# Two-layer network with pooling, expert lookup, gated linear and sparse attention

A Trainium2 kernel in raw Bass, and a series of changes to it. Each change is traced through the code, then its result is given.

The kernel programs each engine by hand: SP streams weights through a ring of four slots, PE forms numbered matmul groups that rotate over four PSUM banks, and ACT or DVE evacuates each group. `group_full` tells a reader that a group is in its bank, and `freed[ACT_]` and `freed[DVE_]` count the groups that each reader has taken, with `TAKEN` holding the count at which a given group is done. Pool gathers expert rows and loads late tables, while most intermediate tiles share one SBUF tensor, `arena`, in successive phases. Further semaphores such as `normed`, `added`, `c_pos` and `late` order the accesses that are not covered by the group counts.

## The inputs

The reference program's inputs, by name, type and shape:

~~~text
x: float32 [1, 256, 1024]
g_mix: float32 [1, 1024]
w_in: float32 [1, 1024, 4096]
pool_group_w: float32 [1, 4, 128, 128]
pool_scale: float32 [1, 512]
conv_w: float32 [1, 3, 512]
w_branch_pool: float32 [1, 512, 1024]
w_branch_conv: float32 [1, 512, 1024]
w_out: float32 [1, 1024, 1024]
g_ffn: float32 [1, 1024]
w_q: float32 [1, 1024, 2048]
sub_keys: float32 [1, 8, 2, 128, 128]
expert_u: float32 [1, 16384, 1024]
expert_v: float32 [1, 16384, 1024]
g_final: float32 [1024]
mem_2: float32 [1, 256, 1024]
norm_mix_2: float32 [2, 1024]
norm_mem_2: float32 [2, 1024]
w_mem_kv_2: float32 [2, 1024, 512]
w_out_2: float32 [2, 1024, 1024]
norm_ffn_2: float32 [2, 1024]
w_up_2: float32 [2, 1024, 5632]
conv_w_2: float32 [2, 3, 5632]
conv_b_2: float32 [2, 5632]
w_down_2: float32 [2, 2816, 1024]
gla_w_in_2: float32 [1, 1024, 2576]
gla_w_gate_up_2: float32 [1, 16, 384]
gla_b_gate_2: float32 [1, 384]
gla_out_norm_2: float32 [1, 192]
nsa_w_in_2: float32 [1, 1024, 1060]
kv_norm_2: float32 [1024]
w_kv_shared_2: float32 [1024, 1536]
cmp_pos_2: float32 [2, 32, 64]
cmp_w1_2: float32 [2, 2048, 128]
cmp_b1_2: float32 [2, 128]
cmp_w2_2: float32 [2, 128, 64]
cmp_b2_2: float32 [2, 64]
rel_bias_2: float32 [32, 12]
final_norm_2: float32 [1024]
~~~

## The kernel

This version passes the check below. Parts that the changes do not touch are left out, as marked.

~~~python
import concourse.bass as bass
from concourse import mybir
from contextlib import ExitStack
S = 256
D = 1024
KT = D // 128
TT = S // 128
HEADS, TOPK, NKEYS = 8, 16, 128
UNITS = TT * HEADS
NBUF = 8
RING = 4
SLOT = 24 * 128
FT = 2816 // 128
GH, DK, DV = 4, 96, 192
LEVELS = 9
NC = (S - 32) // 16 + 1
EPS = 1e-6
ACT_, DVE_ = "act", "dve"
STREAM = [("win", 16, 2048), ("mix", 4, 2048), ("wout", 4, 2048), ("wq", 8, 2048), ("keys", 1, 2048),
          ("memkv", 4, 2048), ("gla96", 8, 1536), ("glamq", 1, 2048), ("glalr", 1, 128), ("glav", 2, 3072),
          ("wout0", 4, 2560), ("ffn0", FT, 3072), ("kv", 6, 2048), ("nsaq", 3, 2048), ("nsamq", 1, 2048), ("nsagl", 1, 288),
          ("wout1", 4, 2048), ("ffn1", FT, 3072)]
SLOT0 = {}
_n = 0
for _name, _c, _w in STREAM:
    SLOT0[_name] = _n
    _n += _c
GROUPS = [("bias", 2, ACT_), ("mean_x", 1, DVE_), ("win", 16, ACT_), ("poolmap", 2, ACT_), ("mix", 8, DVE_),
          ("wout", 4, DVE_), ("mean_ffn", 1, DVE_), ("mean_mem", 1, DVE_), ("wq", 8, ACT_), ("scores", 8, ACT_), ("memkv", 4, ACT_),
          ("peer_back", 4, DVE_), ("mean_fin", 1, DVE_), ("mean_mix0", 1, DVE_), ("gla_in", 14, ACT_),
          ("gla_gate", 2, ACT_), ("gla_pair", 2 * LEVELS - 1, DVE_), ("gla_ms", 2, DVE_), ("wout0", 4, DVE_),
          ("mean_f0", 1, DVE_), ("ffn0", FT, DVE_), ("mean_kv", 1, DVE_), ("flip", 6, ACT_), ("kv", 6, ACT_), ("nsaq", 3, ACT_),
          ("cmp_hid", 2, ACT_), ("nsamq", 1, ACT_), ("cmp_out", 1, DVE_), ("nsagl", 1, ACT_), ("cmp_s", 2 * TT, DVE_),
          ("cmp_pT", 6, ACT_),
          ("wout1", 4, DVE_), ("mean_f1", 1, DVE_), ("ffn1", FT, DVE_), ("mean_out", 1, DVE_)]
GROUP0, TAKER, TAKEN = {}, [], []
for _name, _c, _e in GROUPS:
    GROUP0[_name] = len(TAKER)
    for _ in range(_c):
        TAKER.append(_e)
        TAKEN.append(TAKER.count(_e))
USED = []
# ... lines 43 to 56 left out
PRM = {}
# ... lines 58 to 64 left out
PRM_W = _n
CST = {}
# ... lines 67 to 70 left out
CST_W = _n
class Steps:
    def __init__(self, eng, sem):
        self.eng, self.sem, self.n, self.at = eng, sem, 0, None
    def __call__(self, ins):
        ins.then_inc(self.sem, 1)
        self.n += 1
    def join(self):
        self.eng.wait_ge(self.sem, self.n if self.at is None else self.at + (self.n - self.n0))
    def body(self, i, first, each):
        self.n0, self.each = self.n, each
        self.at = (i - first) * each + self.n
    def left(self, iterations):
        assert self.n - self.n0 == self.each, (self.n - self.n0, self.each)
        self.n = self.n0 + iterations * self.each
        self.at = None
def program(nc, a, out):
    f32, u32, bf16 = mybir.dt.float32, mybir.dt.uint32, mybir.dt.bfloat16
    ALU, ACT, AX = mybir.AluOpType, mybir.ActivationFunctionType, mybir.AxisListType
    X = AX.X
    ctx = ExitStack()
    with ctx:
        def sb(name, shape, dt=f32):
            return ctx.enter_context(nc.sbuf_tensor(name, shape, dt))
        def sem(name):
            return ctx.enter_context(nc.semaphore(name))
        wring = sb("wring", [128, RING, SLOT])
        xT = sb("xT", [128, KT, S])
        hT = sb("hT", [128, KT, S])
        cst = sb("cst", [128, CST_W])
        prm = sb("prm", [128, PRM_W])
        memk = sb("memk", [128, 2, 2, S])
        memv = sb("memv", [128, 2, TT, 256])
        zero = sb("zero", [128, 512], bf16)
        eps = sb("eps", [128, 1])
        AW = 31900
        arena = sb("arena", [128, AW])
        free = {"at": 0}
        def phase(at=0):
            free["at"] = at
        def take(*shape, rows=128):
            n = 1
            for d in shape:
                n *= d
            o = free["at"]
            free["at"] += n
            assert free["at"] <= AW, free["at"]
            v = arena[0:rows, o:o + n]
            if len(shape) == 2:
                v = v.rearrange("p (a b) -> p a b", b=shape[1])
            if len(shape) == 3:
                v = v.rearrange("p (a b c) -> p a b c", b=shape[1], c=shape[2])
            if len(shape) == 4:
                v = v.rearrange("p (a b c d) -> p a b c d", b=shape[1], c=shape[2], d=shape[3])
            return v
        def C(name, w, rows=128):
            return cst[0:rows, CST[name]:CST[name] + w]
        def P(name, i=0, w=1, rows=128):
            return prm[0:rows, PRM[name] + i:PRM[name] + i + w]
# ... lines 130 to 150 left out
        G = take(NBUF, 2 * D)
# ... lines 152 to 211 left out
        kvc = take(2, 2, S)
        ksw = take(2, 2, S)
        vsw = take(2, TT, 256)
        nq = take(6, S)
        nmq = take(2, S)
        ngl = take(TT, 36)
        kcT = take(2, NC)
        vc = take(256, rows=NC)
        hid = take(2, 60)
        cE = take(TT, 12 * NC)
        cm = take(TT, 12)
        csum = take(TT, 12)
        cr = take(TT, 12)
        gcmp = take(TT, 12)
        nm = take(2, 2)
        ns = take(2, 2)
        nr = take(2, 2)
        tpos = take(2, 32, 30)
        w1_at = free["at"]
        w1 = take(2, 32, 128)
        phase(w1_at)
        pcT = take(TT, 12, 128, rows=NC)
        naT = take(6, S)
        moT1 = take(2, S)
        nE = take(2, 2, S)
        nP = take(2, 4, 128)
        bank = [ctx.enter_context(nc.psum_tensor(f"bank{b}", [128, 512], f32)) for b in range(4)]
        wide = ctx.enter_context(nc.psum_tensor("wide", [128, 4, 512], f32))
        x_in = sem("x_in")
# ... lines 241 to 258 left out
        dots, gelu, wts, diags, v_used = sem("dots"), sem("gelu"), sem("wts"), sem("diags"), sem("v_used")
        peer_sum, peer_out = sem("peer_sum"), sem("peer_out")
        onehot_in, bias_dram = sem("onehot_in"), sem("bias_dram")
        g_turn, g_l, g_cs, g_dif, g_exp, g_qk, g_done, g_sq, g_out = [sem(n) for n in (
            "gla_pairs_used", "gate_logs", "gate_sums", "gla_to_middle", "gla_decay", "gla_decayed", "gla_summed", "gla_squared", "gla_out")]
        a_s, a_m, a_e, a_p, a_t, a_c, a_o, a_done = [sem(n) for n in (
            "att_scores", "att_max", "att_exp", "att_probs", "att_turned", "att_probsT", "att_sum", "att_out")]
        f_lin, f_conv, f_silu, f_hid, f_down, f_sum = [sem(n) for n in (
            "ffn_lin", "ffn_conv", "ffn_silu", "ffn_hidden", "ffn_down", "ffn_summed")]
        c_pos, c_hid, c_kv, c_e, c_x, c_p = [sem(n) for n in (
            "cmp_windows", "cmp_hidden", "cmp_kv", "cmp_shifted", "cmp_exp", "cmp_probs")]
        stored = sem("stored")
        JOBS = [(0, "mem", h, 1) for h in range(4)]
        JOBS += [(1, "mem", h, 1) for h in range(4)]
        JOBS += [(1, "nsa", h, tt) for tt in range(TT) for h in range(12)]
        JOBS0, JOBS1, JOBS2 = range(0, 4), range(4, 8), range(8, len(JOBS))
        def job_bufs(layer):
            return (attE, attP, attm, atts, attr, moT, gmq) if layer == 0 else (nE, nP, nm, ns, nr, moT1, nmq)
        block = ctx.enter_context(nc.Block())
        @block.sync
        def _(sp):
            sp.dma_start(xT[:], a["xT"]).then_inc(x_in, 16)
            sp.dma_start(cst[:], a["cst"]).then_inc(loaded, 16)
            sp.dma_start(prm[:], a["prm"]).then_inc(loaded, 16)
            for name, slots, width in STREAM:
                n0 = SLOT0[name]
                def load(slot, s, more=0):
                    if n0 + s >= RING:
                        kind, count = USED[n0 + s - RING]
                        sp.wait_ge(group_full if kind == "group" else f_down, more + count)
                    sp.dma_start(wring[:, (n0 + s) % RING, 0:width], a[name][slot]).then_inc(w_full[(n0 + s) % RING], 16)
                rounds = (slots - RING) // RING if slots >= 3 * RING else 0
                for s in range(RING if rounds else 0):
                    load(s, s)
                if name == "win":
                    sp.dma_start(memT, a["memT"]).then_inc(more_in, 16)
                    sp.dma_start(invcnt, a["invcnt"]).then_inc(more_in, 16)
                if rounds:
                    with sp.Fori(0, rounds) as i:
                        for s in range(RING, 2 * RING):
                            load(i * RING + s, s, i * RING)
                for s in range(RING * (rounds + 1) if rounds else 0, slots):
                    load(s, s)
            for n in range(4):
                sp.wait_ge(normed, 8 * 10 + 2 * n + 2)
                sp.dma_start(out[:, 2 * n:2 * n + 2, :], hT[:, 2 * n:2 * n + 2, :]).then_inc(stored, 16)
            sp.wait_ge(stored, 64)
        @block.gpsimd
        def _(pool):
            def gather(par, u, first):
                pool.wait_ge(idx_ready, u + 1)
                pool.sem_inc(fence["pool"])
                for s in range(TOPK):
                    b = s % NBUF
                    if not (first and s < NBUF):
                        pool.wait_ge(v_used, 16 * u + (s - NBUF + 1))
                        pool.sem_inc(fence["pool"])
                    pool.indirect_dma_start(out=G[:, b, :], out_offset=None, in_=a["uv"],
                                            in_offset=bass.IndirectOffsetOnAxis(ap=idx[par][:, s:s + 1], axis=0),
                                            bounds_check=NKEYS * NKEYS - 1, oob_is_err=True).then_inc(g_full[b], 16)
            rows = a["rows"].tensor
            pool.dma_start(onehots, a["onehot"]).then_inc(onehot_in, 16)
            pool.wait_ge(freed[ACT_], 2)
            pool.dma_start(a["rows"], tb).then_inc(bias_dram, 16)
            pool.wait_ge(bias_dram, 16)
            pool.wait_ge(normed, 32)
            gather(0, 0, True)
            gather(1, 1, False)
            with pool.Fori(1, UNITS // 2) as i:
                gather(0, 2 * i, False)
                gather(1, 2 * i + 1, False)
            pool.wait_ge(normed, 40)
            pool.dma_start(reset, a["reset"]).then_inc(late, 16)
            pool.dma_start(lvmask, a["lvmask"]).then_inc(late, 16)
            for n in range(LEVELS - 1):
                m = 1 << n
                pool.wait_ge(g_cs, 1 if m <= 8 else 2)
                if n >= 3:
                    pool.wait_ge(g_qk, n - 1)
                c = cs[0 if m <= 8 else 1].rearrange("p h (c j) -> p (h c) j", j=2 * m)
                nc.gpsimd.tensor_tensor(dec[n % 3].rearrange("p h (c j) -> p (h c) j", j=2 * m), c,
                                        c[:, :, m - 1:m].broadcast_to([DK, GH * S // (2 * m), 2 * m]), ALU.subtract)\
                    .then_inc(g_dif, 1)
            pool.wait_ge(added, 12)
            pool.dma_start(w1, a["w1"]).then_inc(late, 16)
            pool.dma_start(hank, bass.AP(rows, 512, [[1, 128], [896, 12], [1, S]])).then_inc(late, 16)
            pool.dma_start(biasC, bass.AP(rows, 0, [[16, NC], [896, 12], [1, S]])).then_inc(late, 16)
        @block.scalar
        def _(act):
            steps = Steps(act, sact)
            def copy(o, i, scale=1.0, func=ACT.Copy, bias=None):
                kw = {"bias": bias} if bias is not None else {}
                return nc.scalar.activation(o, i, func, scale=scale, **kw)
            def full(stage, i=0):
                act.wait_ge(group_full, GROUP0[stage] + i + 1)
                return bank[(GROUP0[stage] + i) % 4]
            def halves(b, rows=128):
                return b[0:rows, :].rearrange("p (a t) -> p a t", a=2)
            def square(o, i, wait, at):
                for n in range(4):
                    act.wait_ge(wait, at[n])
                    copy(o[:, 2 * n:2 * n + 2, :], i[:, 2 * n:2 * n + 2, :], func=ACT.Square).then_inc(squared, 1)
            def root(stage, i=0, rows=128, n=S):
                b = full(stage, i)[0:rows, 0:n]
                copy(b, b, func=ACT.Sqrt, bias=eps[0:rows]).then_inc(rooted, 1)
            square(sq, xT, x_in, [16] * 4)
            for i in range(2):
                n = 512 if i == 0 else 384
                copy(tb[:, 512 * i:512 * i + n], full("bias", i)[0:12, 0:n])\
                    .then_inc(freed[ACT_], 1)
            act.wait_ge(zeroed, 6)
            root("mean_x")
            square(sqm, memT, more_in, [32] * 4)
            for i in range(8):
                b = full("win", i)
                if i == 0:
                    act.wait_ge(zeroed, 4)
                dst = zp[0][:, 2 * i:2 * i + 2, 16:16 + S] if i < 2 else zc[:, 2 * i - 4:2 * i - 2, :]
                copy(dst, halves(b)).then_inc(freed[ACT_], 1)
            with act.Fori(2, 4) as i:
                for s in range(4):
                    act.wait_ge(group_full, i * 4 + (GROUP0["win"] + s + 1))
                    copy(zg[:, bass.ds(i * 8 + (2 * s - 16), 2), :], halves(bank[(GROUP0["win"] + s) % 4]),
                         func=ACT.Sigmoid).then_inc(freed[ACT_], 1)
            for i in range(2):
                b = full("poolmap", i)
                for j in range(2):
                    ins = copy(poolT[:, 2 * i + j, :], b[:, j * S:(j + 1) * S], scale=P("pool_scale", 2 * i + j))
                ins.then_inc(freed[ACT_], 1)
            square(sq, xT, added, [1, 2, 3, 4])
            root("mean_ffn")
            root("mean_mem")
            for i in range(8):
                copy(qTa[:, 2 * i:2 * i + 2, :], halves(full("wq", i))).then_inc(freed[ACT_], 1)
            for i in range(8):
                copy(scores[:, 2 * i:2 * i + 2, :], halves(full("scores", i))).then_inc(freed[ACT_], 1)
            act.wait_ge(freed[ACT_], TAKEN[GROUP0["poolmap"] + 1] + 16)
            copy(sc[0], scores[:, 0, :].rearrange("p (a b) -> p a b", a=2)).then_inc(sc_ready, 1)
            for l in range(2):
                copy(memk[:, l], halves(full("memkv", 2 * l))).then_inc(freed[ACT_], 1)
                copy(memv[:, l], halves(full("memkv", 2 * l + 1))).then_inc(freed[ACT_], 1)
            def unit(par, u, first, last):
                if not last:
                    act.wait_ge(idx_ready, u + 1)
                    nxt = scores[:, u + 1, :] if isinstance(u, int) else scores[:, bass.ds(u + 1, 1), :].rearrange(
                        "p o n -> p (o n)")
                    copy(sc[1 - par].rearrange("p a b -> p (a b)"), nxt).then_inc(sc_ready, 1)
                act.wait_ge(fs_ready, u + 1)
                nc.scalar.activation(gexp[par], fs[par], ACT.Exp, bias=negm[par],
                                     accum_out=gsum[par]).then_inc(gexp_ready, 1)
                for q in range(4):
                    act.wait_ge(dots, u * 16 + (4 * q + 4))
                    copy(act4[q % 2], dot[par][:, 4 * q:4 * q + 4], func=ACT.Gelu).then_inc(gelu, 1)
                    act.wait_ge(wts, u * 4 + (q + 1))
                    if not (first and q < 2):
                        act.wait_ge(v_used, u * 16 + (4 * q - 4))
                    for e in range(4):
                        ins = copy(diag[:, q % 2, e, :], ident, scale=wv[par][:, 4 * q + e:4 * q + e + 1])
# ... lines 417 to 496 left out
            def attend(jobs):
                expo(jobs[0])
                expo(jobs[1])
                for J in jobs:
                    outs(J)
                    if J + 2 in jobs:
                        expo(J + 2)
            act.wait_ge(g_out, 1)
            attend(JOBS0)
            def ffn(stage, layer):
                steps.join()
                g0, k0 = GROUP0[stage], layer * FT
                def lin(j, k):
                    act.wait_ge(group_full, j + (g0 + 1))
                    if not isinstance(j, int) or j >= 2 or layer:
                        act.wait_ge(f_hid, j + (k0 - 1))
                    b = bank[(g0 + k) % 4]
                    wcol = PRM["ffn_w"] + layer * 132
                    bcol = PRM["ffn_b"] + layer * 44
                    for c in range(2):
                        if isinstance(j, int):
                            o = c * FT + j
                            w2_, b_ = prm[:, wcol + 3 * o + 2:wcol + 3 * o + 3], prm[:, bcol + o:bcol + o + 1]
                        else:
                            w2_ = prm[:, bass.ds(j * 3 + (wcol + 3 * c * FT + 2), 1)]
                            b_ = prm[:, bass.ds(j + (bcol + c * FT), 1)]
                        ins = copy(fy[:, k % 2, c, :], b[:, c * S:(c + 1) * S], func=ACT.Identity, scale=w2_, bias=b_)
                    ins.then_inc(f_lin, 1)
                def silu(j, k):
                    act.wait_ge(f_conv, j + (k0 + 1))
                    copy(fsa[:, k % 2, :], fy[:, k % 2, 0, :], func=ACT.Silu).then_inc(f_silu, 1)
                for j in range(2):
                    lin(j, j)
                    silu(j, j)
                with act.Fori(0, (FT - 2) // 4) as i:
                    for s in range(4):
                        lin(i * 4 + (s + 2), s + 2)
                        silu(i * 4 + (s + 2), s + 2)
# ... lines 535 to 538 left out
            root("mean_kv")
            for n in range(6):
                copy(biasT[:, 2 * n:2 * n + 2, :], halves(full("flip", n))).then_inc(freed[ACT_], 1)
            for i in range(6):
                b = halves(full("kv", i))
                dst = kvc[:, i] if i < 2 else ksw[:, i - 2] if i < 4 else vsw[:, i - 4]
                copy(dst, b).then_inc(freed[ACT_], 1)
            for i in range(3):
                copy(nq[:, 2 * i:2 * i + 2, :], halves(full("nsaq", i)), scale=0.125).then_inc(freed[ACT_], 1)
            for base in range(2):
                b = full("cmp_hid", base)
                for kind in range(2):
                    ins = copy(hid[:, kind, 30 * base:30 * base + 30], b[:, 30 * kind:30 * kind + 30], func=ACT.Silu,
                               bias=P("cmp_b1", kind))
                ins.then_inc(freed[ACT_], 1)
            copy(nmq, halves(full("nsamq")), scale=0.125).then_inc(freed[ACT_], 1)
            copy(ngl, full("nsagl")[:, 0:72].rearrange("p (t g) -> p t g", t=TT), func=ACT.Sigmoid).then_inc(freed[ACT_], 1)
            for t in range(TT):
                act.wait_ge(c_e, 2 * t + 2)
                copy(cE[:, t, :], cE[:, t, :], func=ACT.Exp).then_inc(c_x, 1)
            attend(JOBS1)
            for n in range(6):
                t, c = divmod(n, 3)
                copy(pcT[:, t, 4 * c:4 * c + 4, :], full("cmp_pT", n)[0:NC, :].rearrange("p (h q) -> p h q", h=4))\
# ... lines 563 to 570 left out
        def _(dve):
            steps = Steps(dve, sdve)
            V = nc.vector
            def full(stage, i=0):
                dve.wait_ge(group_full, GROUP0[stage] + i + 1)
                return bank[(GROUP0[stage] + i) % 4]
            def halves(b, rows=128):
                return b[0:rows, :].rearrange("p (a t) -> p a t", a=2)
            def norm(stage, src, outs):
                b = full(stage)
                norm.n += 1
                dve.wait_ge(rooted, norm.n)
                steps(V.reciprocal(b[:, 0:S], b[:, 0:S]))
                steps.join()
                for dst, gain, col in outs:
                    for k in range(KT):
                        V.scalar_tensor_tensor(out=dst[:, k, :], in0=src[:, k, :], scalar=P(gain, col + k), in1=b[:, 0:S],
                                               op0=ALU.mult, op1=ALU.mult).then_inc(normed, 1)
                dve.drain().then_inc(freed[DVE_], 1)
            norm.n = 0
            V.memset(zero[:], 0.0).then_inc(zeroed, 1)
# ... lines 592 to 594 left out
            V.memset(eps[:], EPS).then_inc(zeroed, 1)
            dve.wait_ge(x_in, 16)
            dve.wait_ge(loaded, 32)
            norm("mean_x", xT, [(hT, "g_mix", 0)])
            dve.wait_ge(freed[ACT_], TAKEN[GROUP0["win"] + 1])
            dve.wait_ge(zeroed, 5)
            dve.wait_ge(more_in, 32)
            src = zp[0]
            for g in range(4):
                dst = zp[1 + g % 2]
                sh = 1 << g
                steps(V.tensor_tensor(dst[:, g:4, 16:16 + S], src[:, g:4, 16:16 + S], src[:, g:4, 16 - sh:16 - sh + S], ALU.add))
                steps.join()
                steps(V.tensor_tensor(pooled[:, g, :], dst[:, g, 16:16 + S], invcnt[:, g, :], ALU.mult))
                steps.join()
                src = dst
            V.tensor_tensor(pooled, pooled, zp[0][:, :, 16:16 + S], ALU.subtract).then_inc(pool_done, 1)
            dve.wait_ge(freed[ACT_], TAKEN[GROUP0["win"] + 7])
            steps(V.tensor_tensor(cu[:, :, 2:2 + S], zc[:, 0:4, :], zc[:, 8:12, :], ALU.mult))
            steps.join()
            for t in range(4):
                steps(V.tensor_scalar(cy[:, t, :], cu[:, t, 2:2 + S], P("conv_w", 3 * t + 2), None, ALU.mult))
            steps.join()
            for tap in (1, 0):
                for t in range(4):
                    steps(V.scalar_tensor_tensor(out=cy[:, t, :], in0=cu[:, t, tap:tap + S], scalar=P("conv_w", 3 * t + tap),
                                                 in1=cy[:, t, :], op0=ALU.mult, op1=ALU.add))
                steps.join()
            V.tensor_tensor(convT, cy, zc[:, 4:8, :], ALU.mult).then_inc(conv_done, 1)
            dve.wait_ge(freed[ACT_], TAKEN[GROUP0["poolmap"] + 1])
            dve.wait_ge(conv_done, 1)
            for m in range(KT):
                b = full("mix", m)
                if m >= 2:
                    dve.wait_ge(mixed, m - 1)
                V.tensor_tensor(mixtmp[:, m % 2], halves(b), zg.rearrange("p (g k) t -> p g k t", g=2)[:, :, m, :],
                                ALU.mult).then_inc(freed[DVE_], 1)
                dve.wait_ge(freed[DVE_], TAKEN[GROUP0["mix"] + m])
                V.tensor_tensor(mT[:, m, :], mixtmp[:, m % 2, 0, :], mixtmp[:, m % 2, 1, :], ALU.add).then_inc(mixed, 1)
            def add_groups(stage):
                for i in range(4):
                    b = full(stage, i)
                    V.tensor_tensor(xT[:, 2 * i:2 * i + 2, :], halves(b), xT[:, 2 * i:2 * i + 2, :], ALU.add)\
                        .then_inc(added, 1)
                    add_groups.n += 1
                    dve.drain().then_inc(freed[DVE_], 1)
            add_groups.n = 0
            add_groups("wout")
            norm("mean_ffn", xT, [(hT, "g_ffn", 0)])
            norm("mean_mem", memT, [(memn[0], "norm_mem", 0), (memn[1], "norm_mem", 8)])
            def join():
                steps.join()
                dve.sem_inc(fence["dve"])
            def topk16(vals, ixs, src, work, n):
                for p in range(n):
                    steps(V.max(vals[p][:, 0:8], src[p]))
# ... lines 651 to 690 left out
            SELECT = 2 + 4 + 2 + 2 + 2 + 1 + 2 + 1 + 1 + 2 + 2 + 2 + 1
# ... lines 692 to 708 left out
            WEIGH = 2
            def keep_sum(tt):
                dve.wait_ge(peer_sum, tt + 1)
                steps(V.tensor_copy(peer_o[:, tt, 0:512], bank[0][:]))
                steps.join()
                V.tensor_copy(peer_o[:, tt, 512:1024], bank[1][:]).then_inc(peer_out, 1)
# ... lines 715 to 750 left out
            def decayed(n):
                if n >= 2:
                    dve.wait_ge(group_full, GROUP0["gla_pair"] + 2 * n)
                dve.wait_ge(g_exp, n + 1)
                V.tensor_tensor(qe[n % 2], gq, dec[n % 3], ALU.mult)
                V.tensor_tensor(ke[n % 2], gk, dec[n % 3], ALU.mult).then_inc(g_qk, 1)
# ... lines 757 to 818 left out
            def attend(jobs):
                maxi(jobs[0])
                maxi(jobs[1])
                probs(jobs[0])
                for J in jobs:
                    if J + 1 in jobs:
                        probs(J + 1)
                    if J + 2 in jobs:
                        maxi(J + 2)
# ... lines 828 to 830 left out
            def ffn(stage, layer):
                g0, k0 = GROUP0[stage], layer * FT
                d0 = TAKEN[g0] - 1
                wcol = PRM["ffn_w"] + layer * 132
                def tile(j, k):
                    dve.wait_ge(f_lin, j + (k0 + 1))
                    b = bank[(g0 + k) % 4]
                    for tap in (1, 0):
                        sh = 2 - tap
                        for c in range(2):
                            if isinstance(j, int):
                                o = wcol + 3 * (c * FT + j) + tap
                                w_ = prm[:, o:o + 1]
                            else:
                                w_ = prm[:, bass.ds(j * 3 + (wcol + 3 * c * FT + tap), 1)]
                            ins = V.scalar_tensor_tensor(out=fy[:, k % 2, c, sh:S], in0=b[:, c * S:c * S + S - sh], scalar=w_,
                                                         in1=fy[:, k % 2, c, sh:S], op0=ALU.mult, op1=ALU.add)
                            if tap == 0 and c == 0:
                                ins.then_inc(f_conv, 1)
                            elif tap == 0 and c == 1:
                                ins.then_inc(freed[DVE_], 1)
                            else:
                                steps(ins)
                        if tap:
                            steps.join()
                    dve.wait_ge(f_silu, j + (k0 + 1))
                    dve.wait_ge(freed[DVE_], j + (d0 + 1))
                    if not isinstance(j, int) or j >= 2 or layer:
                        dve.wait_ge(f_down, j + (k0 - 1))
                    V.tensor_tensor(fh[:, k % 2, :], fsa[:, k % 2, :], fy[:, k % 2, 1, :], ALU.mult).then_inc(f_hid, 1)
                for j in range(2):
                    tile(j, j)
                with dve.Fori(0, (FT - 2) // 4) as i:
                    steps.body(i, 0, 8)
                    for s in range(4):
                        tile(i * 4 + (s + 2), s + 2)
                    steps.left((FT - 2) // 4)
                dve.wait_ge(f_sum, layer + 1)
                for n in range(4):
                    V.tensor_tensor(xT[:, 2 * n:2 * n + 2, :], wide[:, n, :].rearrange("p (a t) -> p a t", a=2),
                                    xT[:, 2 * n:2 * n + 2, :], ALU.add).then_inc(added, 1)
                add_groups.n += 4
                dve.wait_ge(added, add_groups.n)
            ffn("ffn0", 0)
            norm("mean_kv", xT, [(hT, "kv_norm", 0), (xn1, "norm_mix", 8)])
            dve.wait_ge(freed[ACT_], TAKEN[GROUP0["kv"] + 1])
            for kind in range(2):
                for gp in range(2):
                    base = kvc[:, kind, gp, :]
                    win = bass.AP(base.tensor, base.offset, [list(base.ap[0]), [1, 32], [16, NC]])
                    ps = P("cmp_pos", 32 * kind, 32).unsqueeze(2).broadcast_to([128, 32, NC])
                    ins = V.tensor_tensor(tpos[:, kind, :, gp * NC:(gp + 1) * NC], win, ps, ALU.add)
                    ins.then_inc(c_pos, 1)
            b = full("cmp_out")
            for base in range(2):
                lo = 64 * base
                steps(V.tensor_scalar(kcT[lo:lo + 64].rearrange("p a n -> p (a n)"), b[lo:lo + 64, 30 * base:30 * base + 30],
                                      prm[lo:lo + 64, PRM["cmp_b2k"]:PRM["cmp_b2k"] + 1], None, ALU.add))
            steps.join()
            V.tensor_tensor(vc.rearrange("p (g d) -> p g d", g=4), b[0:NC, 64:320].rearrange("p (g d) -> p g d", g=4),
                            P("cmp_b2v", 0, 64, rows=NC).unsqueeze(1).broadcast_to([NC, 4, 64]), ALU.add)\
                .then_inc(freed[DVE_], 1)
            dve.wait_ge(freed[ACT_], TAKEN[GROUP0["nsagl"]])
            for n in range(2 * TT):
                t, base = divmod(n, 2)
# ... lines 896 to 900 left out
                V.tensor_tensor(cE[:, t, 90 * base:90 * base + 90].rearrange("p (h n) -> p h n", h=6), sv,
                                mx.unsqueeze(2).broadcast_to([128, 6, NC]), ALU.add).then_inc(c_e, 1)
                dve.drain().then_inc(freed[DVE_], 1)
            for t in range(TT):
                for base in range(2):
# ... lines 906 to 908 left out
            for t in range(TT):
                dve.wait_ge(c_x, t + 1)
                ev = cE[:, t, :].rearrange("p (h n) -> p h n", h=12)
                steps(V.tensor_reduce(csum[:, t, :], ev, X, ALU.add))
# ... lines 913 to 921 left out
                steps.join()
                V.tensor_tensor(ev, ev, cr[:, t, :].unsqueeze(2).broadcast_to([128, 12, NC]), ALU.mult).then_inc(c_p, 1)
            attend(JOBS1)
            attend(JOBS2)
# ... lines 926 to 930 left out
        def _(pe):
            MM = nc.tensor.matmul
            def begin(stage, i=0):
                g = GROUP0[stage] + i
                if g >= 4:
                    pe.wait_ge(freed[TAKER[g - 4]], TAKEN[g - 4])
                return bank[g % 4]
            def slot(name, i):
                n = SLOT0[name] + i
                pe.wait_ge(w_full[n % RING], 16 * (n // RING + 1))
                return wring[:, n % RING, :]
            def mean(stage, src, before):
                b = begin(stage)
                for k in range(KT):
                    if k % 2 == 0:
                        pe.wait_ge(squared, before + k // 2 + 1)
                    ins = MM(b[:, 0:S], C("mean_d", 128), src[:, k, :], start=k == 0, stop=k == KT - 1)
                ins.then_inc(group_full, 1)
            def project(w, src, b, rows=128, tiles=2, kt=KT, width=None, norms=None):
                width = width or rows
                for m in range(tiles):
                    for k in range(kt):
                        if norms is not None and m == 0:
                            pe.wait_ge(normed, norms + k + 1)
                        ins = MM(b[0:rows, m * S:(m + 1) * S], w[:, (m * kt + k) * width:(m * kt + k) * width + rows],
                                 src[:, k, :], start=k == 0, stop=k == kt - 1)
                return ins
            def done(ins, stage=None):
                ins.then_inc(group_full, 1)
            pe.wait_ge(loaded, 32)
            pe.wait_ge(onehot_in, 16)
            for i in range(2):
# ... lines 963 to 968 left out
            with pe.Fori(1, 4) as i:
                for s in range(4):
                    g = GROUP0["win"] + s
                    if s < 4:
                        pe.wait_ge(freed[ACT_], i * 4 + (TAKEN[g] - 4))
                    n = SLOT0["win"] + s
                    pe.wait_ge(w_full[n % RING], (i + 1) * 16)
# ... lines 976 to 983 left out
            pe.wait_ge(conv_done, 1)
            pe.wait_ge(freed[ACT_], TAKEN[GROUP0["poolmap"] + 1])
            for i in range(4):
                w = slot("mix", i)
# ... lines 988 to 1150 left out
            def turn(J):
                layer, kind, h, tt = JOBS[J]
                E = job_bufs(layer)[0]
# ... lines 1154 to 1185 left out
            def attend(jobs):
                score(jobs[0])
                score(jobs[1])
                for J in jobs:
                    turn(J)
                    if J + 2 in jobs:
                        score(J + 2)
                    values(J)
# ... lines 1194 to 1206 left out
            def ffn(stage, layer, norms):
                g0, n0, k0 = GROUP0[stage], SLOT0[stage], layer * FT
                for n in range(4):
                    MM(wide[:, n, :], zero[:, 0:128], zero[:], start=True, stop=False)
                d0 = TAKEN[g0] - 1
                def up(j, k, norms=None):
                    pe.wait_ge(freed[DVE_], j + (d0 - 3))
                    n = n0 + k
                    if isinstance(j, int):
                        pe.wait_ge(w_full[n % RING], 16 * ((n0 + j) // RING + 1))
                    else:
                        pe.wait_ge(w_full[n % RING], up.i * 16 + 16 * (n // RING + 1))
                    done(project(wring[:, n % RING, :], hT, bank[(g0 + k) % 4], norms=norms))
                def down(j, k):
                    pe.wait_ge(f_hid, j + (k0 + 1))
                    w = wring[:, (n0 + k) % RING, :]
                    for m in range(KT):
                        ins = MM(wide[:, m // 2, (m % 2) * S:(m % 2 + 1) * S], w[:, (16 + m) * 128:(17 + m) * 128],
                                 fh[:, k % 2, :], start=False, stop=False)
                    ins.then_inc(f_down, 1)
                up(0, 0, norms)
                with pe.Fori(0, (FT - 2) // 4) as i:
                    up.i = i
                    for s in range(4):
                        up(i * 4 + (s + 1), s + 1)
                        down(i * 4 + s, s)
                up(FT - 1, FT - 1)
                down(FT - 2, FT - 2)
                down(FT - 1, FT - 1)
                for n in range(4):
                    ins = MM(wide[:, n, :], zero[:, 0:128], zero[:], start=False, stop=True)
                ins.then_inc(f_sum, 1)
# ... lines 1239 to 1250 left out
                w = slot("kv", i)
                for t in range(TT):
                    for k in range(KT):
                        ins = MM(b[:, t * 256:(t + 1) * 256], hT[:, k, t * 128:(t + 1) * 128], w[:, k * 256:(k + 1) * 256],
                                 start=k == 0, stop=k == KT - 1)
                done(ins)
            for i in range(3):
                b = begin("nsaq", i)
                done(project(slot("nsaq", i), xn1, b, norms=None if i else 64))
            pe.wait_ge(c_pos, 4)
            for base in range(2):
                b = begin("cmp_hid", base)
                lo = 64 * base
                for kind in range(2):
                    for l in range(32):
                        ins = MM(b[:, 30 * kind:30 * kind + 30], w1[lo:lo + 64, kind, l, :], tpos[lo:lo + 64, kind, l, :],
                                 start=l == 0, stop=l == 31)
                done(ins)
            b = begin("nsamq")
            done(project(slot("nsamq", 0), xn1, b))
            b = begin("cmp_out")
            pe.wait_ge(freed[ACT_], TAKEN[GROUP0["cmp_hid"] + 1])
            MM(b[:, 0:60], P("cmp_w2k", 0, 128), hid[:, 0, :], start=True, stop=True)
            for gp in range(2):
                for base in range(2):
                    o = 64 + (2 * gp + base) * 64
                    ins = MM(b[0:NC, o:o + 64], hid[:, 1, base * 30 + gp * NC:base * 30 + (gp + 1) * NC], P("cmp_w2v", 0, 64),
                             start=True, stop=True)
            done(ins)
            b = begin("nsagl")
            w = slot("nsagl", 0)
# ... lines 1282 to 1285 left out
            done(ins)
            pe.wait_ge(freed[DVE_], TAKEN[GROUP0["cmp_out"]])
            for n in range(2 * TT):
                t, base = divmod(n, 2)
# ... lines 1290 to 1297 left out
                done(ins)
            pe.wait_ge(freed[ACT_], TAKEN[GROUP0["nsagl"]])
            attend(JOBS1)
            for n in range(6):
                t, c = divmod(n, 3)
                b = begin("cmp_pT", n)
                pe.wait_ge(c_p, t + 1)
                for j in range(4):
                    h = 4 * c + j
                    ins = nc.tensor.transpose(b[0:NC, j * 128:(j + 1) * 128], cE[:, t, h * NC:(h + 1) * NC], ident)
                done(ins)
            pe.wait_ge(freed[ACT_], TAKEN[GROUP0["cmp_pT"] + 5])
            attend(JOBS2)
            pe.wait_ge(a_done, JOBS2.stop)
# ... lines 1312 to 1323 left out
def pack(w, width=128):
    kt, nt = w.shape[0] // 128, w.shape[1] // width
    t = w.reshape(kt, 128, nt, width).transpose(2, 1, 0, 3).reshape(nt // 2, 2, 128, kt * width)
    return t.transpose(0, 2, 1, 3).reshape(nt // 2, 128, 2 * kt * width)
def moving(w):
    return w.reshape(w.shape[0] // 128, 128, -1).transpose(1, 0, 2).reshape(1, 128, -1)
def layout(i):
# ... lines 1331 to 1334 left out
    L = {}
# ... lines 1336 to 1359 left out
    kv = i["w_kv_shared_2"].reshape(D, 6, 256)
    L["kv"] = cat([pack(kv[:, n]) for n in (0, 1, 2, 4)] + [moving(kv[:, n]) for n in (3, 5)])
    nw = i["nsa_w_in_2"][0]
    perm = lambda w: w.reshape(2, 2, 3, 64, -1).transpose(0, 2, 1, 3, 4).reshape(768, -1)
    L["nsaq"] = pack(np.ascontiguousarray(perm(nw[:, 0:768].T).T))
    L["nsamq"] = pack(nw[:, 804:1060])
    L["nsagl"] = moving(nw[:, 768:804])
    L["wout1"] = pack(cat([perm(wo[1][0:768]), wo[1][768:]]))
    L["uv"] = cat([i["expert_u"][0], i["expert_v"][0]], 1)
    L["w1"] = np.tile(i["cmp_w1_2"].reshape(2, 32, 64, 128).transpose(2, 0, 1, 3), (2, 1, 1, 1))
    p = np.zeros((128, PRM_W), f)
    def put(name, v):
        p[0:v.shape[0], PRM[name]:PRM[name] + v.shape[1]] = v
    put("g_mix", col(i["g_mix"][0]))
    put("g_ffn", col(i["g_ffn"][0]))
    put("g_final", col(i["g_final"]))
    put("norm_mix", col(i["norm_mix_2"]))
    put("norm_mem", col(i["norm_mem_2"]))
    put("norm_ffn", col(i["norm_ffn_2"]))
# ... lines 1379 to 1387 left out
    put("cmp_b2k", np.tile(i["cmp_b2_2"][0], 2)[:, None])
    put("cmp_b2v", np.tile(i["cmp_b2_2"][1][None], (NC, 1)))
    put("group_w", i["pool_group_w"][0].transpose(1, 0, 2).reshape(128, 512))
    put("cmp_w2k", np.tile(i["cmp_w2_2"][0], (1, 2)))
    put("cmp_w2v", i["cmp_w2_2"][1])
    put("w_gate_up", i["gla_w_gate_up_2"][0])
    put("cmp_pos", np.tile(i["cmp_pos_2"].transpose(2, 0, 1).reshape(64, 64), (2, 1)))
# ... lines 1395 to 1407 left out
    L["invcnt"] = np.tile(np.stack([1.0 / np.minimum(t + 1, w) for w in (2, 4, 8, 16)]).astype(f)[None], (128, 1, 1))
    L["reset"] = np.tile(np.stack([np.arange(GH * S) % n != 0 for n in (16, S)]).astype(f)[None], (DK, 1, 1))
# ... lines 1410 to 1421 left out
def kernel(**inputs):
# ... lines 1423 to 1428 left out
    a = {k: nc.dram_tensor(k + "_dram", v.shape, f32, kind="ExternalInput").ap() for k, v in arrays.items()}
    a["rows"] = nc.dram_tensor("rows_dram", (12, 896), f32, kind="Internal").ap()
    out = nc.dram_tensor("out_dram", (128, KT, S), f32, kind="ExternalOutput").ap()
# ... lines 1432 to 1436 left out
~~~

## The check

Each version is built for the chip and then run in the instruction-level simulator with its race detector on. The run must end, and the outputs must be finite and agree with the reference within bounds. A version can fail by a data race (a PSUM bank conflict among them), a semaphore race, a deadlock, NaN or inf, wrong values, a read of memory that it has not written, or a refusal by the build. The simulator fills memory that was never written with NaN and refuses most reads of bytes that still belong to an earlier tile.

## Change 1, to the kernel above

~~~diff
--- before.py
+++ after.py
@@ -621,7 +621,7 @@
                                                  in1=cy[:, t, :], op0=ALU.mult, op1=ALU.add))
                 steps.join()
             V.tensor_tensor(convT, cy, zc[:, 4:8, :], ALU.mult).then_inc(conv_done, 1)
-            dve.wait_ge(freed[ACT_], TAKEN[GROUP0["poolmap"] + 1])
+            dve.wait_ge(freed[ACT_], 18)
             dve.wait_ge(conv_done, 1)
             for m in range(KT):
                 b = full("mix", m)
~~~

The DVE's wait on `freed[ACT_]` ahead of the `mix` loop becomes the literal 18 in place of the count of the last `poolmap` copy. Two things are to be checked: whether every part of `zg` that the loop reads is written once `freed[ACT_]` reaches 18, and whether `full("mix", m)` orders the loop's other accesses behind the ACT's `poolmap` copies into `poolT`.

`freed[ACT_]` is raised by two `bias` copies, by eight `win` copies in `range(8)`, and four times in each of the two trips of `act.Fori(2, 4)`: 2 + 8 + 8 = 18. ScalarE's queue is strict FIFO, so increment 18 belongs to the last Sigmoid copy. The slices `i * 8 + (2 * s - 16)` start at 0, 2, 4, 6 for `i` = 2 and at 8, 10, 12, 14 for `i` = 3. All sixteen rows of `zg` are therefore written at 18, and the loop reads rows `m` and 8 + `m`.

The `poolmap` copies into `poolT` take counts 19 and 20. On the PE, `pe.wait_ge(freed[ACT_], TAKEN[GROUP0["poolmap"] + 1])` asks for 20 ahead of the `mix` groups. `GROUP0["mix"]` is 21, so `full("mix", 0)` waits for `group_full` 22, which the PE raises only past that wait.

Each iteration calls `full` before it writes `mixtmp` or `mT`, so both `poolT` copies are finished by the first of those writes. The DVE loop itself does not read `poolT`, and no access is left without its order.

Verdict: it passes the check.

Result: the version passed the check.

## Change 2, to the kernel above

~~~diff
--- before.py
+++ after.py
@@ -392,7 +392,7 @@
                 copy(qTa[:, 2 * i:2 * i + 2, :], halves(full("wq", i))).then_inc(freed[ACT_], 1)
             for i in range(8):
                 copy(scores[:, 2 * i:2 * i + 2, :], halves(full("scores", i))).then_inc(freed[ACT_], 1)
-            act.wait_ge(freed[ACT_], TAKEN[GROUP0["poolmap"] + 1] + 16)
+            act.wait_ge(freed[ACT_], 18 + 16)
             copy(sc[0], scores[:, 0, :].rearrange("p (a b) -> p a b", a=2)).then_inc(sc_ready, 1)
             for l in range(2):
                 copy(memk[:, l], halves(full("memkv", 2 * l))).then_inc(freed[ACT_], 1)
~~~

The ACT's wait on `freed[ACT_]` before it copies `scores[:, 0, :]` into `sc[0]` is now for 18 + 16. Two things are to be checked: whether the write of `scores[:, 0, :]` is complete when `freed[ACT_]` reaches that count, and whether the rows of `scores` written after that count are ordered by some other wait before `unit` reads them.

By the end of `poolmap` the ACT has raised `freed[ACT_]` 20 times, and the eight `wq` copies bring it to 28. The `scores` copies take counts 29 to 36, copy `i` writing rows 2`i` and 2`i` + 1. Row 0 is written by the copy that makes the count 29. A wait for 34 lies behind it, so the copy into `sc[0]` reads finished data.

Count 34 leaves out copies 6 and 7, which write rows 12 to 15. `unit` reads row `u + 1`, so it first needs row 12 at `u` = 11. Before any unit, the ACT takes the `memkv` groups, numbers 51 to 54, and `full("memkv", 3)` waits for `group_full` 55.

Groups 53 and 54 use banks 1 and 2, the banks of groups 49 and 50, which are `scores` 6 and 7. `begin` hands out a bank only after `freed[TAKER[g - 4]]` reaches `TAKEN[g - 4]`, here 35 and 36. Passing `full("memkv", 3)` thus puts the ACT behind count 36, with every row of `scores` written before `unit` reads one.

Verdict: it passes the check.

Result: the version passed the check.

## Change 3, on top of change 1

~~~diff
--- before.py
+++ after.py
@@ -392,7 +392,7 @@
                 copy(qTa[:, 2 * i:2 * i + 2, :], halves(full("wq", i))).then_inc(freed[ACT_], 1)
             for i in range(8):
                 copy(scores[:, 2 * i:2 * i + 2, :], halves(full("scores", i))).then_inc(freed[ACT_], 1)
-            act.wait_ge(freed[ACT_], TAKEN[GROUP0["poolmap"] + 1] + 16)
+            act.wait_ge(freed[ACT_], 18 + 16)
             copy(sc[0], scores[:, 0, :].rearrange("p (a b) -> p a b", a=2)).then_inc(sc_ready, 1)
             for l in range(2):
                 copy(memk[:, l], halves(full("memkv", 2 * l))).then_inc(freed[ACT_], 1)
@@ -609,7 +609,7 @@
                 steps.join()
                 src = dst
             V.tensor_tensor(pooled, pooled, zp[0][:, :, 16:16 + S], ALU.subtract).then_inc(pool_done, 1)
-            dve.wait_ge(freed[ACT_], TAKEN[GROUP0["win"] + 7])
+            dve.wait_ge(freed[ACT_], 8)
             steps(V.tensor_tensor(cu[:, :, 2:2 + S], zc[:, 0:4, :], zc[:, 8:12, :], ALU.mult))
             steps.join()
             for t in range(4):
~~~

Two waits on `freed[ACT_]` become literals: 18 + 16 before the ACT's copy into `sc[0]`, and 8 before the DVE forms `cu`. Two things are to be checked: whether every later read of `scores` is ordered behind the copy that wrote its row, and whether `zc[:, 0:4, :]` and `zc[:, 8:12, :]` are both written once `freed[ACT_]` reaches 8.

The copy behind the first wait reads `scores[:, 0, :]`. Rows 0 and 1 are written by the first `scores` copy, the ACT's increment 29, so 18 + 16 = 34 covers that read. The other rows are not reached, because the DVE forms `cu` long before any `scores` group exists.

After the two `bias` copies, `win` copy `i` raises `freed[ACT_]` to `i` + 3. From `i` = 2 on, the destination is `zc[:, 2 * i - 4:2 * i - 2, :]`. Rows 0 to 7 are complete at counts 5, 6, 7 and 8; rows 8 and 9 at count 9, and rows 10 and 11 at count 10.

The DVE can pass its wait as soon as copy `i` = 5 ends. Its earlier waits ask for `x_in`, `loaded`, the `mean_x` group, `rooted`, count 4, `zeroed`, `more_in` and its own steps, none of which involves copies 6 and 7. The multiply into `cu` then takes `zc[:, 8:12, :]` as its second input, while the ACT still has two 512-element copies to make for those four rows. The DVE reads bytes of `arena` that have not been written.

Verdict: it reads memory that it has not written, or goes out of bounds.

Result: the version read memory that it had not written, or went out of bounds.

~~~text
RuntimeError: Attempt to read data for sbuf tensor arena (id: 15) accessed memory that's uninitialized
~~~

## Change 4, to the kernel above

This one passes the check and is taken as given; a later change starts from it.

~~~diff
--- before.py
+++ after.py
@@ -265,8 +265,8 @@
             "att_scores", "att_max", "att_exp", "att_probs", "att_turned", "att_probsT", "att_sum", "att_out")]
         f_lin, f_conv, f_silu, f_hid, f_down, f_sum = [sem(n) for n in (
             "ffn_lin", "ffn_conv", "ffn_silu", "ffn_hidden", "ffn_down", "ffn_summed")]
-        c_pos, c_hid, c_kv, c_e, c_x, c_p = [sem(n) for n in (
-            "cmp_windows", "cmp_hidden", "cmp_kv", "cmp_shifted", "cmp_exp", "cmp_probs")]
+        c_pos, c_turn, c_moved, c_e, c_x, c_p = [sem(n) for n in (
+            "cmp_windows", "cmp_turned_windows", "cmp_windows_moved", "cmp_shifted", "cmp_exp", "cmp_probs")]
         stored = sem("stored")
         JOBS = [(0, "mem", h, 1) for h in range(4)]
         JOBS += [(1, "mem", h, 1) for h in range(4)]
~~~

## Change 5, to the kernel above

~~~diff
--- before.py
+++ after.py
@@ -103,6 +103,10 @@
         memv = sb("memv", [128, 2, TT, 256])
         zero = sb("zero", [128, 512], bf16)
         eps = sb("eps", [128, 1])
+        f32r = mybir.dt.float32r
+        meanr = sb("meanr", [128, 128], f32r)
+        with ExitStack() as early:
+            sqr = early.enter_context(nc.sbuf_tensor("sqr", [128, KT, S], f32r))
         AW = 31900
         arena = sb("arena", [128, AW])
         free = {"at": 0}
@@ -361,7 +365,9 @@
             def root(stage, i=0, rows=128, n=S):
                 b = full(stage, i)[0:rows, 0:n]
                 copy(b, b, func=ACT.Sqrt, bias=eps[0:rows]).then_inc(rooted, 1)
-            square(sq, xT, x_in, [16] * 4)
+            act.wait_ge(loaded, 32)
+            copy(meanr[:], C("mean_d", 128))
+            square(sqr, xT, x_in, [16] * 4)
             for i in range(2):
                 n = 512 if i == 0 else 384
                 copy(tb[:, 512 * i:512 * i + n], full("bias", i)[0:12, 0:n])\
@@ -944,7 +950,7 @@
                 for k in range(KT):
                     if k % 2 == 0:
                         pe.wait_ge(squared, before + k // 2 + 1)
-                    ins = MM(b[:, 0:S], C("mean_d", 128), src[:, k, :], start=k == 0, stop=k == KT - 1)
+                    ins = MM(b[:, 0:S], meanr[:] if src is sq else C("mean_d", 128), sqr[:, k, :] if src is sq else src[:, k, :], start=k == 0, stop=k == KT - 1)
                 ins.then_inc(group_full, 1)
             def project(w, src, b, rows=128, tiles=2, kt=KT, width=None, norms=None):
                 width = width or rows
~~~

The first squares go to a float32r tile `sqr`, allocated in a scope closed before `arena`, and `mean` reads `sqr` and a rounded copy `meanr` whenever its source is `sq`. Two things are to be checked: whether `sqr` holds the current squares at every `mean` call given `sq`, and whether no tile of `arena` shares the bytes of `sqr` while they are in use.

Only the first `square` call is redirected to `sqr`. The call `square(sq, xT, added, [1, 2, 3, 4])` ahead of `root("mean_ffn")` still writes `sq`, while `mean` given `sq` now reads `sqr` alone. The squares formed after `added` are not written through `sqr`, which is one fault.

The block `with ExitStack() as early:` holds one line and ends before `arena = sb("arena", [128, AW])`. Leaving it frees the 8 × 256 × 4 = 8,192 bytes per partition of `sqr`, and `arena` is the next allocation, with 127,600 bytes. They could not lie apart: the printed tiles with `sqr`, leaving out `cst` and `prm`, take 211,060 bytes, `group_w`, `ffn_w` and `ffn_b` in `prm` add 3,456, and about 212,992 are usable.

ACT writes and PE reads those bytes as `sqr`, while `take` hands out the same bytes to tiles of `arena`. The change adds no wait that orders one use against the other. The PE's read of `sqr` in `mean` falls on bytes that `arena` also claims and is refused as it is made, before any output can be compared.

Verdict: it reads memory that it has not written, or goes out of bounds.

Result: the version read memory that it had not written, or went out of bounds.

~~~text
RuntimeError: Attempt to read data for sbuf tensor sqr (id: 16) accessed memory that's potentially conflicting with
  - arena (line 94, 
~~~

## Change 6, on top of change 4

~~~diff
--- before.py
+++ after.py
@@ -30,7 +30,7 @@
           ("peer_back", 4, DVE_), ("mean_fin", 1, DVE_), ("mean_mix0", 1, DVE_), ("gla_in", 14, ACT_),
           ("gla_gate", 2, ACT_), ("gla_pair", 2 * LEVELS - 1, DVE_), ("gla_ms", 2, DVE_), ("wout0", 4, DVE_),
           ("mean_f0", 1, DVE_), ("ffn0", FT, DVE_), ("mean_kv", 1, DVE_), ("flip", 6, ACT_), ("kv", 6, ACT_), ("nsaq", 3, ACT_),
-          ("cmp_hid", 2, ACT_), ("nsamq", 1, ACT_), ("cmp_out", 1, DVE_), ("nsagl", 1, ACT_), ("cmp_s", 2 * TT, DVE_),
+          ("cmp_hid", 1, ACT_), ("nsamq", 1, ACT_), ("cmp_out", 1, DVE_), ("nsagl", 1, ACT_), ("cmp_s", 2 * TT, DVE_),
           ("cmp_pT", 6, ACT_),
           ("wout1", 4, DVE_), ("mean_f1", 1, DVE_), ("ffn1", FT, DVE_), ("mean_out", 1, DVE_)]
 GROUP0, TAKER, TAKEN = {}, [], []
@@ -218,6 +218,7 @@
         kcT = take(2, NC)
         vc = take(256, rows=NC)
         hid = take(2, 60)
+        LH = 16
         cE = take(TT, 12 * NC)
         cm = take(TT, 12)
         csum = take(TT, 12)
@@ -226,9 +227,10 @@
         nm = take(2, 2)
         ns = take(2, 2)
         nr = take(2, 2)
-        tpos = take(2, 32, 30)
+        places = take(2, 2, LH, 30)
+        turned_places = take(2, LH, 30)
         w1_at = free["at"]
-        w1 = take(2, 32, 128)
+        w1 = take(2, LH, 128)
         phase(w1_at)
         pcT = take(TT, 12, 128, rows=NC)
         naT = take(6, S)
@@ -343,6 +345,9 @@
             pool.dma_start(w1, a["w1"]).then_inc(late, 16)
             pool.dma_start(hank, bass.AP(rows, 512, [[1, 128], [896, 12], [1, S]])).then_inc(late, 16)
             pool.dma_start(biasC, bass.AP(rows, 0, [[16, NC], [896, 12], [1, S]])).then_inc(late, 16)
+            pool.wait_ge(c_turn, 8)
+            pool.dma_start(places[64:128, 0], turned_places[0:64]).then_inc(c_moved, 16)
+            pool.dma_start(places[0:64, 1], turned_places[64:128]).then_inc(c_moved, 16)
         @block.scalar
         def _(act):
             steps = Steps(act, sact)
@@ -545,12 +550,10 @@
                 copy(dst, b).then_inc(freed[ACT_], 1)
             for i in range(3):
                 copy(nq[:, 2 * i:2 * i + 2, :], halves(full("nsaq", i)), scale=0.125).then_inc(freed[ACT_], 1)
-            for base in range(2):
-                b = full("cmp_hid", base)
-                for kind in range(2):
-                    ins = copy(hid[:, kind, 30 * base:30 * base + 30], b[:, 30 * kind:30 * kind + 30], func=ACT.Silu,
-                               bias=P("cmp_b1", kind))
-                ins.then_inc(freed[ACT_], 1)
+            b = full("cmp_hid")
+            for kind in range(2):
+                ins = copy(hid[:, kind, :], b[:, 60 * kind:60 * kind + 60], func=ACT.Silu, bias=P("cmp_b1", kind))
+            ins.then_inc(freed[ACT_], 1)
             copy(nmq, halves(full("nsamq")), scale=0.125).then_inc(freed[ACT_], 1)
             copy(ngl, full("nsagl")[:, 0:72].rearrange("p (t g) -> p t g", t=TT), func=ACT.Sigmoid).then_inc(freed[ACT_], 1)
             for t in range(TT):
@@ -874,13 +877,18 @@
             ffn("ffn0", 0)
             norm("mean_kv", xT, [(hT, "kv_norm", 0), (xn1, "norm_mix", 8)])
             dve.wait_ge(freed[ACT_], TAKEN[GROUP0["kv"] + 1])
-            for kind in range(2):
-                for gp in range(2):
-                    base = kvc[:, kind, gp, :]
-                    win = bass.AP(base.tensor, base.offset, [list(base.ap[0]), [1, 32], [16, NC]])
-                    ps = P("cmp_pos", 32 * kind, 32).unsqueeze(2).broadcast_to([128, 32, NC])
-                    ins = V.tensor_tensor(tpos[:, kind, :, gp * NC:(gp + 1) * NC], win, ps, ALU.add)
-                    ins.then_inc(c_pos, 1)
+            for turned in (True, False):
+                for base in range(2):
+                    lo, half = 64 * base, 1 - base if turned else base
+                    for kind in range(2):
+                        for gp in range(2):
+                            src = kvc[lo:lo + 64, kind, gp, LH * half:S]
+                            win = bass.AP(src.tensor, src.offset, [list(src.ap[0]), [1, LH], [16, NC]])
+                            o = PRM["cmp_pos"] + 32 * kind + LH * half
+                            ps = prm[lo:lo + 64, o:o + LH].unsqueeze(2).broadcast_to([64, LH, NC])
+                            dst = turned_places[lo:lo + 64, kind] if turned else places[lo:lo + 64, base, kind]
+                            V.tensor_tensor(dst[:, :, gp * NC:(gp + 1) * NC], win, ps, ALU.add)\
+                                .then_inc(c_turn if turned else c_pos, 1)
             b = full("cmp_out")
             for base in range(2):
                 lo = 64 * base
@@ -1257,19 +1265,18 @@
             for i in range(3):
                 b = begin("nsaq", i)
                 done(project(slot("nsaq", i), xn1, b, norms=None if i else 64))
-            pe.wait_ge(c_pos, 4)
-            for base in range(2):
-                b = begin("cmp_hid", base)
-                lo = 64 * base
-                for kind in range(2):
-                    for l in range(32):
-                        ins = MM(b[:, 30 * kind:30 * kind + 30], w1[lo:lo + 64, kind, l, :], tpos[lo:lo + 64, kind, l, :],
-                                 start=l == 0, stop=l == 31)
-                done(ins)
+            pe.wait_ge(c_pos, 8)
+            pe.wait_ge(c_moved, 32)
+            b = begin("cmp_hid")
+            for kind in range(2):
+                for l in range(LH):
+                    ins = MM(b[:, 60 * kind:60 * kind + 60].rearrange("p (a n) -> p a n", a=2), w1[:, kind, l, :],
+                             places[:, :, kind, l, :], start=l == 0, stop=l == LH - 1)
+            done(ins)
             b = begin("nsamq")
             done(project(slot("nsamq", 0), xn1, b))
             b = begin("cmp_out")
-            pe.wait_ge(freed[ACT_], TAKEN[GROUP0["cmp_hid"] + 1])
+            pe.wait_ge(freed[ACT_], TAKEN[GROUP0["cmp_hid"]])
             MM(b[:, 0:60], P("cmp_w2k", 0, 128), hid[:, 0, :], start=True, stop=True)
             for gp in range(2):
                 for base in range(2):
@@ -1366,7 +1373,7 @@
     L["nsagl"] = moving(nw[:, 768:804])
     L["wout1"] = pack(cat([perm(wo[1][0:768]), wo[1][768:]]))
     L["uv"] = cat([i["expert_u"][0], i["expert_v"][0]], 1)
-    L["w1"] = np.tile(i["cmp_w1_2"].reshape(2, 32, 64, 128).transpose(2, 0, 1, 3), (2, 1, 1, 1))
+    L["w1"] = i["cmp_w1_2"].reshape(2, 2, 16, 64, 128).transpose(1, 3, 0, 2, 4).reshape(128, 2, 16, 128)
     p = np.zeros((128, PRM_W), f)
     def put(name, v):
         p[0:v.shape[0], PRM[name]:PRM[name] + v.shape[1]] = v
~~~

The compression's hidden layer becomes one `cmp_hid` group contracting over 128 partitions, with half the windows moved across partitions by DMA. Two things are to be checked: whether `places` holds, when the matmuls read it, the window positions that `w1` keeps on the same partitions, and whether the arena bytes of `turned_places`, `w1` and the tiles after `phase(w1_at)` are free when each is written.

With `turned`, the DVE puts positions 16–31 of base 0 in `turned_places[0:64]` and positions 0–15 of base 1 in `turned_places[64:128]`. Otherwise it fills `places[0:64, 0]` with 0–15 and `places[64:128, 1]` with 16–31. The DMAs fill `places[64:128, 0]` and `places[0:64, 1]`. Partitions 0–63 thus hold positions 0–15 and the rest 16–31, the split that `transpose(1, 3, 0, 2, 4)` gives `w1`. Each pass makes 2 × 2 × 2 = 8 increments: `c_turn` 8 releases Pool, and the PE waits for `c_pos` 8 and `c_moved` 32, two DMAs of 16.

`places` needs 1,920 words, exactly as `tpos` did. `turned_places` takes 960, and the tiles after `phase(w1_at)` take 7,168. Their sum, 8,128, lies within the 8,192 words that `w1` held in the version it starts from, free of earlier tiles once `added` reaches 12, the wait ahead of the `w1` DMA. The DVE writes `turned_places` after `ffn("ffn0", 0)`, which ends with its own wait on `added`.

`pcT` and `naT` overlie the 4,096 words of the new `w1`. On ACT, DVE and PE, `attend(JOBS1)` and the `pcT` copies follow a wait on `nsagl`, a group behind `cmp_hid`, and matmuls complete in program order.

Verdict: it passes the check.

Result: the version passed the check.
